# Block of convolution, retention, dilated attention, output projection and feed-forward layer

A Trainium2 kernel in Tile, and a series of changes to it. Each change is traced through the code, then its result is given.

The kernel projects the input into convolution, retention and attention branches, keeps the mixed rows in `mix_d`, applies `w_out`, and runs a feed-forward layer whose matrix products use seven half-size products. Every fp32 operand of these products is split into a high and a low part, written by ScalarE and by VectorE or GpSimd, and TensorE adds three matmuls per product in PSUM. While the attention units run, `fill()` advances the generator `early`, which multiplies mixes 0 to 4 by `w_out[d][:, 0:KA]` for four quarters of 512 columns and stores `xT` plus the sums in `part_d`. `ahead`, fired from `todo` by `tick()`, loads mixes 5 and 6 and the remaining `w_out` rows for `out_half`, through the same pools: `stage` "raw" with 3 slots, `actp` "act" with 8 and `wcp` "w" with 6. A tile gets its slot at its first write, tiles of one tag in code order, and keeps it until its last reader is done.

## The inputs

The reference program's inputs, by name, type and shape:

~~~text
x: float32 [1, 2048, 1024]
norm1_g: float32 [1, 1024]
w_in: float32 [1, 1024, 2816]
conv_w: float32 [1, 31, 256]
conv_b: float32 [1, 256]
conv_g: float32 [1, 256]
ret_g: float32 [1, 384]
q_g: float32 [1, 64]
k_g: float32 [1, 64]
w_out: float32 [1, 1024, 1024]
norm2_g: float32 [1, 1024]
w_ff1: float32 [1, 1024, 4096]
w_ff2: float32 [1, 4096, 1024]
rel_bias: float32 [32, 6]
~~~

## The kernel

This version passes the check below. Parts that the changes do not touch are left out, as marked.

~~~python
import math
from contextlib import ExitStack, nullcontext
import numpy as np
import concourse.bass as bass
from concourse import mybir
from concourse._compat import with_exitstack
F32 = mybir.dt.float32
F32R = mybir.dt.float32r
I32 = mybir.dt.int32
AF = mybir.ActivationFunctionType
ALU = mybir.AluOpType
AX = mybir.AxisListType
PSUM = bass.MemoryType.PSUM
DRAM = bass.MemoryType.DRAM
P = 128
D = 1024
KT = D // P
S = 2048
NT = S // P
FF = 4096
NF = FF // P
CONV = 256
TAPS = 31
HEADS = 6
W3 = 384
EPS = 1e-6
DILS = (1, 4, 16)
BIG = 1e30
TW = 384
HALF = 1024
GAP = 2
B3 = 6
MW = 1
LATE = 2
AHEAD = 2
WB = 6
UNITS = 24
LAST = 8
FIRST = 2
KA = 5
PIECES = 171
SLOTS = 190
SKIP = 4
CH = 512
@with_exitstack
def kernel_body(ctx, tc, x, xT, w_in, g1, g2, conv_w, conv_b, conv_g, ret_g, qk_g,
# ... lines 47 to 49 left out
    const = ctx.enter_context(tc.tile_pool(name="const", bufs=1))
    small = ctx.enter_context(tc.tile_pool(name="small", bufs=4))
    dram = ctx.enter_context(tc.tile_pool(name="dram", bufs=1, space=DRAM))
    qkT_d = [[dram.tile([P, 2, CH], F32, name=f"qkT_d{p}_{c}") for c in range(4)] for p in range(3)]
    v_d = dram.tile([S, W3], F32, name="v_d")
    ml_d = [dram.tile([S, 3, 4], F32, name=f"ml_d{p}") for p in range(3)]
    mix_d = [[dram.tile([P, HALF], F32, name=f"mix_d{k}_{h}") for h in range(2)] for k in range(KT)]
    band_d = dram.tile([HEADS * 3, P * TW], F32, name="band_d")
    part_d = [[dram.tile([P, HALF], F32, name=f"part_d{h}_{d}") for d in range(KT)] for h in range(2)]
    x1_d = [[dram.tile([P, HALF], F32, name=f"x1_d{h}_{d}") for d in range(KT)] for h in range(2)]
    NP = NF // 2
    hid_d = [[[dram.tile([P, 2, CH], F32, name=f"hid_d{h}_{j}_{n}") for n in range(3)] +
              [dram.tile([P, 1, CH], F32, name=f"hid_d{h}_{j}_3")] for j in range(NP)] for h in range(2)]
    w2s_d = [[dram.tile([P, 2, CH], F32, name=f"w2s_d{j}_{n}") for n in range(2)] for j in range(NP)]
    def load_const(src, shape, name):
        t = const.tile(shape, F32, name=name)
        nc.sync.dma_start(out=t[:], in_=src)
        return t
    ones = const.tile([P, 1], F32, name="ones")
    nc.vector.memset(ones[:], 1.0)
    g1t = load_const(g1, [P, KT], "g1t")
    rstd = const.tile([P, NT], F32, name="rstd")
    rhalf = const.tile([P, NT], F32, name="rhalf")
    power = const.tile([P, 1], F32, name="power")
    nc.vector.memset(power[:], -0.5)
    def rsqrt(y, x, n):
        nc.gpsimd.tensor_tensor(out=y, in0=x, in1=power[:].to_broadcast([P, n]), op=ALU.pow)
    def bc(ap, shape, axis):
        return ap.unsqueeze(axis).to_broadcast(shape)
    psA = ctx.enter_context(tc.tile_pool(name="psA", bufs=2, space=PSUM))
    consA = ctx.enter_context(tc.tile_pool(name="consA", bufs=1))
    stage = ctx.enter_context(tc.tile_pool(name="stage", bufs=3))
    proj = ExitStack()
    cv1 = proj.enter_context(tc.tile_pool(name="cv1", bufs=1))
    wp = proj.enter_context(tc.tile_pool(name="wp", bufs=48))
    hp = proj.enter_context(tc.tile_pool(name="hp", bufs=6))
    xp = proj.enter_context(tc.tile_pool(name="xp", bufs=2))
    first = ExitStack()
    rp = first.enter_context(tc.tile_pool(name="rp", bufs=2, side="right"))
    glu = ExitStack()
    cvw = glu.enter_context(tc.tile_pool(name="cvw", bufs=16, side="right"))
    cvp = glu.enter_context(tc.tile_pool(name="cvp", bufs=2, side="right"))
    def load_a(src, shape, name, pool=consA):
        t = pool.tile(shape, F32, name=name)
        nc.sync.dma_start(out=t[:], in_=src)
        return t
    w_load = [None]
    def split_weights(c0, n, pool, tag):
        hi, lo = [], []
        for k0 in range(0, KT, 2):
            raw = stage.tile([P, 2, 512], F32, tag="raw", name=f"wraw{c0}_{k0}")
            load = nc.sync.dma_start(out=raw[:, :, :n],
                                     in_=w_in[k0 * P:(k0 + 2) * P, c0:c0 + n].rearrange("(u p) c -> p u c", p=P))
            for u in range(2):
                k = k0 + u
                a = pool.tile([P, n], F32R, tag=tag, name=f"whi{c0}_{k}")
                b = pool.tile([P, n], F32R, tag=tag, name=f"wlo{c0}_{k}")
# ... lines 107 to 115 left out
    def behind_weights():
        return tc.issue_after(w_load[0].ins) if w_load[0] else nullcontext()
    def load_x(i, n=KT):
        xs = xp.tile([P, KT, P], F32, tag="xs", name="xs")
        with behind_weights():
            for k in range(0, KT, n):
                nc.sync.dma_start(out=xs[:, k:k + n, :], in_=xsrc[:, k:k + n, P * i:P * (i + 1)])
        return xs
    def load_xn(i):
        xn = cvp.tile([P, D], F32, tag="xn", name="xn", bufs=1)
        with behind_weights():
            nc.sync.dma_start(out=xn[:], in_=x[i * P:(i + 1) * P, :])
        return xn
    def split_x(xs, n=KT):
        hh = hp.tile([P, KT, P], F32R, tag="h", name="hh")
        hl = hp.tile([P, KT, P], F32R, tag="h", name="hl")
        for k in range(0, KT, n):
            ks = slice(k, k + n)
            nc.scalar.activation(out=hh[:, ks], in_=xs[:, ks], func=AF.Copy)
            nc.vector.tensor_tensor(out=hl[:, ks], in0=xs[:, ks], in1=hh[:, ks].bitcast(F32), op=ALU.subtract)
        return hh, hl
    def gemm(ps, hs, ws):
        hh, hl = hs
        wh, wl = ws
        for k in range(KT):
            for m, (a, b) in enumerate(((hh, wh), (hh, wl), (hl, wh))):
                nc.tensor.matmul(ps, a[:, k, :], b[k][:], start=(k == 0 and m == 0), stop=(k == KT - 1 and m == 2))
    def bias_bands(b):
        bands = stage.tile([33, TW], F32, tag="raw", name="bands")
        nc.sync.dma_start(out=bands[:], in_=bands_c[:, b, :])
        for h0 in range(0, HEADS, 2):
            bt = stage.tile([P, 2, TW], F32, tag="raw", name="bt")
            for u in range(2):
                pb = psA.tile([P, 512], F32, tag="c", name="pb", bufs=1)
                nc.tensor.matmul(pb[:, :TW], rb[:, h0 + u:h0 + u + 1].to_broadcast([33, P]), bands[:],
                                 start=True, stop=True)
                nc.scalar.activation(out=bt[:, u, :], in_=pb[:, :TW], func=AF.Copy)
            for u in range(2):
                nc.sync.dma_start(out=band_d[(h0 + u) * 3 + b].rearrange("(q w) -> q w", w=TW), in_=bt[:, u, :])
    x_first = [load_x(0, 4)]
    hq = {}
    def prefetch(i, n=KT):
        hq[i] = split_x(x_first.pop(0) if x_first else load_x(i), n)
# ... lines 159 to 170 left out
    rb = cv1.tile([33, HEADS], F32, name="rb")
# ... lines 172 to 182 left out
    st8 = cv1.tile([P, 2, 64], F32, name="st8")
    nc.vector.memset(st8[:], 0.0)
    def conv_chunk(c):
        cbuf = cbufs[c]
        accs = [cv1.tile([P, CH], F32, tag=f"acc{j}", name=f"acc{j}")[:] for j in range(2)]
# ... lines 188 to 200 left out
        pm = psA.tile([P, 512], F32, tag="c", name="pm", bufs=1)
        for j in range(2):
            sq = cv1.tile([P, CH], F32, tag="tc", name="sqc")[:]
# ... lines 204 to 207 left out
        ms = small.tile([P, 16], F32, tag="msc", name="msc", bufs=2)
        nc.vector.tensor_scalar(out=ms[:], in0=pm[:, 0:16], scalar1=EPS, scalar2=None, op0=ALU.add)
        rc = small.tile([P, 16], F32, tag="rc", name="rc", bufs=2)
# ... lines 211 to 213 left out
        for j in range(2):
            pr = psA.tile([P, 512], F32, tag="c", name="pr", bufs=1)
# ... lines 216 to 224 left out
            th = cv1.tile([P, CH], F32, tag="tc", name="thc")[:]
# ... lines 226 to 230 left out
    def conv_part(i):
        hs = hq[i]
        xn = xn_first[i] if i < 2 else load_xn(i)
        ms = small.tile([P, 1], F32, tag="ms1", name="ms")
# ... lines 235 to 239 left out
        ps = psA.tile([P, 512], F32, tag="mm", name="ps")
        gemm(ps[:], hs, w_conv)
        aa = cvp.tile([P, CONV], F32, tag="aa", name="aa")
        nc.scalar.activation(out=aa[:], in_=ps[:, 0:CONV], func=AF.Copy, scale=rhalf[:, i:i + 1])
        th = cvp.tile([P, CONV], F32, tag="th", name="th")
# ... lines 245 to 248 left out
        pt = psA.tile([P, 512], F32, tag="pt", name="ptc")
        for j in range(2):
            nc.tensor.transpose(pt[:, j * P:(j + 1) * P], aa[:, j * P:(j + 1) * P], ident[:])
        if i % 4 == 0:
            cbuf = cv1.tile([P, 2, TAPS - 1 + CH], F32, tag="cbuf", name="cbuf", bufs=2)
# ... lines 254 to 264 left out
    def retain(i):
        hs = hq[i]
        rs = rstd[:, i:i + 1]
        rt = rp.tile([P, 2, 2, 32], F32, tag="rt", name="rt")
        nc.sync.dma_start(out=rt[:], in_=rope_c[i * P:(i + 1) * P])
        ps = psA.tile([P, 512], F32, tag="mm", name="ps")
        gemm(ps[:, :W3], hs, w_ret[0])
        raw = rp.tile([P, W3], F32, tag="raw", name="rraw")
        nc.scalar.activation(out=raw[:], in_=ps[:, :W3], func=AF.Copy, scale=rs)
        qk = rp.tile([P, W3], F32, tag="rqk", name="rqk")
        tmp = rp.tile([P, W3], F32, tag="rtmp", name="rtmp")
# ... lines 276 to 285 left out
        ps = psA.tile([P, 512], F32, tag="mm", name="ps")
        gemm(ps[:, :W3], hs, w_ret[1])
        vv = rp.tile([P, W3], F32, tag="rv", name="rv")
# ... lines 289 to 292 left out
        ps = psA.tile([P, 512], F32, tag="mm", name="ps")
        gemm(ps[:, :W3], hs, w_ret[2])
        sg = rp.tile([P, W3], F32, tag="rg", name="rg")
        th = rp.tile([P, W3], F32, tag="rtmp", name="rth")
# ... lines 297 to 301 left out
        pt = psA.tile([P, 512], F32, tag="pt", name="ptr")
# ... lines 303 to 305 left out
        kT = rp.tile([P, 2, P], F32, tag="rkT", name="rkT", bufs=1)
        nc.scalar.activation(out=kT[:, 0, :], in_=pt[:, P:2 * P], func=AF.Copy)
        nc.scalar.activation(out=kT[0:64, 1, :], in_=pt[0:64, 3 * P:4 * P], func=AF.Copy)
        qm = rp.tile([P, HEADS, P], F32, tag="rqm", name="rqm", bufs=1)
# ... lines 310 to 313 left out
        if i > 0:
            qT = rp.tile([P, 2, P], F32, tag="rqT", name="rqT", bufs=1)
# ... lines 316 to 318 left out
        sm = rp.tile([P, HEADS, P], F32, tag="rsm", name="rsm", bufs=1)
        for a, (h0, h1, n) in enumerate(((0, 4, P), (4, 6, 64))):
            sp = psA.tile([P, 512], F32, tag="s", name="rsp")
# ... lines 322 to 325 left out
        if i > 0:
            sd = rp.tile([P, HEADS, 64], F32, tag="rtmp", name="rsd")
# ... lines 328 to 332 left out
        po = psA.tile([P, 512], F32, tag="o", name="rpo", bufs=1)
# ... lines 334 to 352 left out
        sq = rp.tile([P, W3], F32, tag="rtmp", name="rsq")
        nc.scalar.activation(out=sq[:], in_=po[:, :W3], func=AF.Square)
        ss = small.tile([P, HEADS], F32, tag="rss", name="rss")
# ... lines 356 to 358 left out
        rr = small.tile([P, HEADS], F32, tag="rrr", name="rrr")
        rsqrt(rr[:], ss[:], HEADS)
        nc.vector.tensor_tensor(out=rr[:], in0=rr[:], in1=decay[:, 1], op=ALU.mult)
        ro = rp.tile([P, W3], F32, tag="ro", name="ro", bufs=1)
# ... lines 363 to 367 left out
        pt = psA.tile([P, 512], F32, tag="pt", name="ptr2")
        for p in range(3):
            nc.tensor.transpose(pt[:, p * P:(p + 1) * P], ro[:, p * P:(p + 1) * P], ident[:])
        rm = rp.tile([P, 3, P], F32, tag="rm", name="rm", bufs=1)
# ... lines 372 to 379 left out
    def some_conv(n):
        while n and conv_work:
            with tc.issue_after(last[0].ins):
                if next(conv_work[0], "end") == "end":
                    conv_work.pop(0)
                else:
                    n -= 1
    conv_of = [conv_part(i) for i in range(NT)]
    ret_of = [retain(i) for i in range(NT)]
    def go(g, taps=0):
        next(g, None)
        some_conv(taps)
# ... lines 392 to 423 left out
    def att_weights(g):
        w_att.append(split_weights(1664 + g * W3, W3, wp, "w"))
# ... lines 426 to 448 left out
    qkp = second.enter_context(tc.tile_pool(name="qkp", bufs=2, reuse_waits="tile"))
    def att_part(i):
        hs = hq[i]
        qk = []
        ss = small.tile([P, 2 * HEADS], F32, tag="ssq", name="ssq")
        for s in range(2):
            ps = psA.tile([P, 512], F32, tag="mm", name="ps")
            gemm(ps[:, :W3], hs, w_att[s])
            raw = qkp.tile([P, W3], F32, tag="raw", name="raw", bufs=4)
            nc.scalar.activation(out=raw[:], in_=ps[:, :W3], func=AF.Copy, scale=rstd[:, i:i + 1])
            sq = qkp.tile([P, W3], F32, tag="sqq", name="sqq")
# ... lines 460 to 464 left out
        ms = small.tile([P, 12], F32, tag="ms12", name="ms12")
        nc.vector.tensor_scalar(out=ms[:], in0=ss[:], scalar1=1.0 / 64, scalar2=EPS,
                                op0=ALU.mult, op1=ALU.add)
        rq = small.tile([P, 12], F32, tag="rq", name="rq")
# ... lines 469 to 475 left out
        ps = psA.tile([P, 512], F32, tag="mm", name="ps")
        gemm(ps[:, :W3], hs, w_att[2])
        vt = qkp.tile([P, W3], F32, tag="vt", name="vt")
# ... lines 479 to 481 left out
        for s in range(2):
            pt = psA.tile([P, 512], F32, tag="pt", name="ptq")
            for p in range(3):
                nc.tensor.transpose(pt[:, p * P:(p + 1) * P], qk[s][:, p * P:(p + 1) * P], ident[:])
            tt = qkp.tile([P, 3, P], F32, tag="tt", name="tt")
# ... lines 487 to 506 left out
    skp = stk.enter_context(tc.tile_pool(name="skp", bufs=1, side="right", reuse_waits="tile"))
    qs = [skp.tile([P, S], F32R, name=f"qs{h}") for h in range(2)]
    khi = [skp.tile([P, S], F32R, name=f"khi{h}") for h in range(2)]
    klo = [skp.tile([P, S], F32R, name=f"klo{h}") for h in range(2)]
    tabp = stk.enter_context(tc.tile_pool(name="tabp", bufs=1, side="right", reuse_waits="tile"))
    def band_table(p, b, full):
        w = 2 * P if full else P
        t = tabp.tile([P, 2, w], F32, tag=f"tab{b}", name="tab")
        for h in range(2):
            src = band_d[(2 * p + h) * 3 + b][127:127 + P * (TW - 1)].rearrange("(q w) -> q w", w=TW - 1)
            nc.sync.dma_start(out=t[:, h, :], in_=src[:, 2 * P - w:2 * P])
        return t
    def load_tables(p):
        return [band_table(p, b, b < 2) for b in range(3)]
    def build(p, c, wait=0):
        cs = slice(c * CH, (c + 1) * CH)
        for h in range(2):
            raw = stage.tile([P, 2, CH], F32, tag="raw", name="qkraw")
            for u in range(2):
                nc.sync.dma_start(out=raw[u * 64:(u + 1) * 64], in_=qkT_d[p][c][h * 64:(h + 1) * 64])
            def parts(h=h, raw=raw):
                with tc.issue_after(last[0].ins):
                    nc.vector.tensor_copy(out=qs[h][:, cs], in_=raw[:, 0, :])
                    nc.vector.tensor_copy(out=khi[h][:, cs], in_=raw[:, 1, :])
                nc.gpsimd.tensor_tensor(out=qs[h][64:P, cs], in0=raw[64:P, 0, :],
                                        in1=qs[h][64:P, cs].bitcast(F32), op=ALU.subtract)
                nc.gpsimd.tensor_tensor(out=klo[h][:, cs], in0=raw[:, 1, :], in1=khi[h][:, cs].bitcast(F32),
                                        op=ALU.subtract)
            if wait:
                todo.append([wait, parts])
            else:
                parts()
# ... lines 539 to 555 left out
    lp = att.enter_context(tc.tile_pool(name="lp", bufs=4, side="right", reuse_waits="tile"))
    vp = att.enter_context(tc.tile_pool(name="vp", bufs=4, side="right", reuse_waits="tile"))
    actp = ctx.enter_context(tc.tile_pool(name="actp", bufs=8, reuse_waits="tile"))
    wcp = ctx.enter_context(tc.tile_pool(name="wcp", bufs=WB, reuse_waits="tile"))
    late = ExitStack()
    otp = late.enter_context(tc.tile_pool(name="otp", bufs=2, reuse_waits="tile"))
    cp = late.enter_context(tc.tile_pool(name="cp", bufs=2, reuse_waits="tile"))
    sel = cp.tile([12, 3, P], F32R, tag="sel", name="sel", bufs=1)
    selw = stage.tile([12, 3, P], F32, tag="raw", name="selw")
    nc.sync.dma_start(out=selw[:], in_=sel_c)
    nc.gpsimd.tensor_copy(out=sel[:], in_=selw[:])
    def halves(raw, u, on_pool=False):
        nc.scalar.activation(out=u[:, 0, :], in_=raw, func=AF.Copy)
        sub = nc.gpsimd if on_pool else nc.vector
        sub.tensor_tensor(out=u[:, 1, :], in0=raw, in1=u[:, 0, :].bitcast(F32), op=ALU.subtract)
    def load_mix(k, H, c, pool, wait=0):
        u = pool.tile([P, 2, CH], F32R, tag="act", name=f"mix{k}")
        raw = stage.tile([P, CH], F32, tag="raw", name="mixraw")
        nc.sync.dma_start(out=raw[:], in_=mix_d[k][H][:, c * CH:(c + 1) * CH])
        def behind():
            with tc.issue_after(last_exp[0].ins):
                halves(raw[:], u, True)
        if wait:
            todo.append([wait, behind])
        else:
            halves(raw[:], u)
        return u
    def load_wout(d, k0, k1):
        raw = stage.tile([P, k1 - k0, P], F32, tag="raw", name="woraw")
        nc.sync.dma_start(out=raw[:], in_=w_out[d][:, k0:k1])
        hi = wcp.tile([P, k1 - k0, P], F32R, tag="w", name="wohi")
        lo = wcp.tile([P, k1 - k0, P], F32R, tag="w", name="wolo")
        nc.scalar.activation(out=hi[:], in_=raw[:], func=AF.Copy)
        nc.vector.tensor_tensor(out=lo[:], in0=raw[:], in1=hi[:].bitcast(F32), op=ALU.subtract)
        return hi, lo
    turn = [0]
    last_exp = [None]
    def attend(tab, blocks, vt, mls, dst):
# ... lines 594 to 599 left out
        if one:
            sps = [psA.tile([P, 512], F32, tag=("s", "mm")[par], name="sp")] * 2
        else:
            sps = [psA.tile([P, 512], F32, tag=("s", "mm")[h], name="sp") for h in range(2)]
# ... lines 604 to 610 left out
        for h in range(2):
            sp = sps[h]
            o = h * 256 if one else 0
            for u, (qsl, ksl, keys) in enumerate(blocks):
                c0, n = o + u * step, len(keys) * P
                lt = lp.tile([P, 256], F32, tag="lt", name="lt", bufs=14)
# ... lines 617 to 623 left out
        if one:
            pts = [psA.tile([P, 512], F32, tag="pt", name="pt")] * 2
        else:
            pts = [psA.tile([P, 512], F32, tag="pt", name="pt") for _ in blocks]
        st = lp.tile([P, 8, P], F32, tag="st", name="st", bufs=2)
        place, users = {}, {}
        for u, (qsl, ksl, keys) in enumerate(blocks):
            nk = len(keys)
            for h in range(2):
                for c, kv in enumerate(keys):
                    q = (u * 2 + h) if one else h * nk + c
                    nc.tensor.transpose(pts[u][:, q * P:(q + 1) * P], lts[h, u][:, c * P:(c + 1) * P], ident[:])
                    place[u, h, c] = q if one else 4 * u + q
                    if h == 0:
                        users.setdefault(kv, []).append((u, c))
        for u, (qsl, ksl, keys) in enumerate(blocks):
            if u == 0 or not one:
                n = 4 if one else 2 * len(keys)
                src = pts[u][:, :n * P].rearrange("p (a q) -> p a q", q=P)
                if par if one else u == 0:
                    nc.scalar.activation(out=st[:, 4 * u:4 * u + n, :], in_=src, func=AF.Copy)
                else:
                    nc.vector.tensor_copy(out=st[:, 4 * u:4 * u + n, :], in_=src)
        yield
        po = psA.tile([P, 512], F32, tag="o", name="po", bufs=1)
        order = sorted(users, key=lambda kv: -len(users[kv]))
        for i, kv in enumerate(order):
            use = users[kv]
            u0, n = use[0][0], len(use)
            for h in range(2):
                a = [place[u, h, c] for u, c in use]
                mv = st[:, a[0], :] if n == 1 else st[:, a[0]:a[1] + 1:a[1] - a[0], :]
                nc.tensor.matmul(po[h * 64:(h + 1) * 64, u0 * P:(u0 + n) * P],
                                 vt[:, kv, h * 64:(h + 1) * 64], mv,
                                 start=(one or i == 0), stop=(one or i == len(order) - 1))
        pv = po[:, 0:2 * P].rearrange("p (u q) -> p u q", u=2)
        if one:
            nc.vector.tensor_copy(out=dst, in_=pv)
        else:
            nc.scalar.activation(out=dst, in_=pv, func=AF.Copy)
        yield
    def combine(p, g, oT):
        ml = cp.tile([P, 4, 3, 4], F32, tag="ml", name="mlq")
        nc.sync.dma_start(out=ml[:], in_=ml_d[p][g * CH:(g + 1) * CH].rearrange("(n k) b c -> k n b c", k=P))
        yield
        nm = ml[:, :, :, 0:2]
        mn = small.tile([P, 4, 2], F32, tag="mn", name="mn")
        nc.vector.tensor_reduce(out=mn[:], in_=nm.rearrange("p n b h -> p n h b"), axis=AX.X, op=ALU.min)
        e = small.tile([P, 4, 3, 2], F32, tag="e", name="e")
        for b in range(3):
            nc.vector.tensor_tensor(out=e[:, :, b, :], in0=mn[:], in1=nm[:, :, b, :], op=ALU.subtract)
        nc.scalar.activation(out=e[:], in_=e[:], func=AF.Exp)
        se = small.tile([P, 4, 3, 2], F32, tag="se", name="se")
        nc.vector.tensor_tensor(out=se[:], in0=e[:], in1=ml[:, :, :, 2:4], op=ALU.mult)
        den = small.tile([P, 4, 2], F32, tag="den", name="den")
# ... lines 679 to 682 left out
        whl = cp.tile([P, 4, 2, 6], F32R, tag="whl", name="whl")
        e6 = e[:].rearrange("p n b h -> p n (b h)")
        nc.scalar.activation(out=whl[:, :, 0, :], in_=e6, func=AF.Copy)
        nc.vector.tensor_tensor(out=whl[:, :, 1, :], in0=e6, in1=whl[:, :, 0, :].bitcast(F32), op=ALU.subtract)
        yield
        pt = psA.tile([P, 512], F32, tag="pt", name="ptw") if att_open else bank("ptw")
        for n in range(4):
            nc.tensor.transpose(pt[0:12, n * P:(n + 1) * P],
                                whl[:, n, :, :].bitcast(F32).rearrange("p a w -> p (a w)"), ident[:])
        wT = cp.tile([12, CH], F32R, tag="wT", name="wT", bufs=1)
        nc.scalar.activation(out=wT[:], in_=pt[0:12, :], func=AF.Copy)
        for b in range(3):
            pw = psA.tile([P, 512], F32, tag=("o", "pt")[b % 2], name="pw", bufs=(1, 2)[b % 2]) if att_open else bank("pw")
            nc.tensor.matmul(pw[:], sel[:, b, :], wT[:], start=True, stop=True)
            nc.vector.tensor_tensor(out=oT[b], in0=oT[b], in1=pw[:], op=ALU.mult)
        mo = cp.tile([P, CH], F32, tag="mo", name="mo")
        nc.gpsimd.tensor_tensor(out=mo[:], in0=oT[0], in1=oT[1], op=ALU.add)
        nc.gpsimd.tensor_tensor(out=mo[:], in0=mo[:], in1=oT[2], op=ALU.add)
        nc.sync.dma_start(out=mix_d[5 + p][g // 2][:, (g % 2) * CH:(g % 2 + 1) * CH], in_=mo[:])
    def tick():
        for x in todo:
            x[0] -= 1
        due = [x for x in todo if x[0] <= 0]
        todo[:] = [x for x in todo if x[0] > 0]
        for x in due:
            x[1]()
    def add_combine(delay, p, g, oT, gap=GAP):
        c = combine(p, g, oT)
        for n in range(3):
            todo.append([delay + n * gap, lambda: next(c, None)])
    flight = []
    early_mixes = [[], [], [], []]
    def early_mix(q, k):
        t = []
        def begin():
            t.append(stage.tile([P, CH], F32, tag="raw", name="mixraw"))
            nc.sync.dma_start(out=t[0][:], in_=mix_d[k][q // 2][:, q % 2 * CH:(q % 2 + 1) * CH])
        def end():
            u = actp.tile([P, 2, CH], F32R, tag="act", name=f"mix{k}")
            halves(t[0][:], u, True)
            early_mixes[q].append(u)
        return begin, end
    def early_outputs():
        for q in range(4):
            H, cs = q // 2, slice(q % 2 * CH, (q % 2 + 1) * CH)
            if q == 0:
                for k in range(KA):
                    begin, end = early_mix(q, k)
                    begin()
                    yield
                    end()
                    yield
                wo = load_wout(0, 0, KA)
                yield
            mix = early_mixes[q]
            for d in range(KT):
                mine = wo
                if d + 1 < KT or q < 3:
                    wo = load_wout((d + 1) % KT, 0, KA)
                begin, end = early_mix(q + 1, d - 3) if d >= 3 and q < 3 else (None, None)
                if begin:
                    begin()
                xt = lp.tile([P, CH], F32, tag="xe", name="xe", bufs=2)
                nc.sync.dma_start(out=xt[:], in_=xT[d * P:(d + 1) * P, q * CH:(q + 1) * CH])
                ps = psA.tile([P, CH], F32, tag="c", name="pe", bufs=1)
                for k in range(KA):
                    for m, (a, b) in enumerate(((0, 0), (0, 1), (1, 0))):
                        nc.tensor.matmul(ps[:], mine[a][:, k, :], mix[k][:, b, :], start=(k == 0 and m == 0),
                                         stop=(k == KA - 1 and m == 2))
                    if k == 3 and end:
                        end()
                    if k < KA - 1:
                        yield
                nc.vector.tensor_tensor(out=xt[:], in0=xt[:], in1=ps[:], op=ALU.add)
                nc.gpsimd.dma_start(out=part_d[H][d][:, cs], in_=xt[:])
                yield
    early = early_outputs()
    due = [-SKIP * 3 * PIECES]
    def fill():
        due[0] += PIECES
        if due[0] >= SLOTS:
            due[0] -= SLOTS
            next(early, None)
    def unit(u):
        head = flight.pop(0) if u is None or len(flight) == AHEAD else None
        if head:
            next(head)
            fill()
        if u:
            next(u)
            flight.append(u)
            fill()
        if head:
            next(head)
            fill()
    def attention(p):
        pc = slice(p * P, (p + 1) * P)
# ... lines 780 to 783 left out
        oT16 = otp.tile([P, S], F32, tag="o16", name="oT16", bufs=1)
        oT = [[otp.tile([P, HALF], F32, tag=f"o{b}", name=f"oT{b}") for b in range(2)] for _ in range(2)]
        ml16 = cp.tile([P, 16, 4], F32, tag="ml16", name="ml16")
        v16t = [None]
        def branch16(r0):
            if r0 % 4 == 0:
                v16t[0] = vp.tile([P, 4, P], F32, tag="v", name="v16")
# ... lines 791 to 800 left out
        def branch4(half, r, ml):
            m0 = 2 * half
            lo0 = max(m0 - 1, 0)
            vt = vp.tile([P, 4, P], F32, tag="v", name="v4")
# ... lines 805 to 818 left out
        def branch1(n, ml):
            n0 = max(n - 1, 0)
            half, nl = n // 8, n % 8
            vt = vp.tile([P, 4, P], F32, tag="v", name="v1")
# ... lines 823 to 834 left out
        def quarter(g):
            cs = slice(g % 2 * CH, (g % 2 + 1) * CH)
            return [oT[g // 2][0][:, cs], oT[g // 2][1][:, cs], oT16[:, g * CH:(g + 1) * CH]]
        if p:
            todo.append([1, lambda: build(p, 2)])
            todo.append([4, lambda: build(p, 3)])
        else:
            build(0, 3, B3)
        ml4 = [cp.tile([P, 2, 4, 4], F32, tag="ml4", name="ml4") for _ in range(2)]
        ml1 = [cp.tile([P, 8, 4], F32, tag="ml1", name="ml1") for _ in range(2)]
# ... lines 845 to 852 left out
        if p < 2:
            todo.append([3, lambda: build(p + 1, 0)])
        for r in range(4):
            branch4(1, r, ml4[1])
        for n in range(8, 16, 2):
            if p < 2 and n == 12:
                build(p + 1, 1)
            if n == 12:
# ... lines 861 to 863 left out
    def bank(name):
        turn[0] += 1
        tag = ("mm", "s", "pt", "o", "mm", "s", "pt", "c")[turn[0] % 8]
        return psA.tile([P, CH], F32, tag=tag, name=name, bufs=1 if tag in "oc" else 2)
    att_open = True
    mix0, wout0 = [[], []], []
    def ahead(k, d):
        if k is not None:
            for c in range(2):
                mix0[c].append(load_mix(k, 0, c, actp, MW))
        if d is not None:
            wout0.append(load_wout(d, KA, KT))
    for p in range(3):
        if p == 2:
            todo.append([17, lambda: ahead(5, None)])
            todo.append([19, lambda: ahead(6, None)])
            todo.append([21, lambda: ahead(None, 0)])
            todo.append([23, lambda: ahead(None, 1)])
            todo.append([24, lambda: ahead(None, 2)])
        attention(p)
    while flight:
        unit(None)
        tick()
    for _ in early:
        pass
# ... lines 889 to 891 left out
    ur = ctx.enter_context(tc.tile_pool(name="ur", bufs=UNITS, side="right", reuse_waits="tile"))
    tp = ctx.enter_context(tc.tile_pool(name="tp", bufs=2, side="right", reuse_waits="tile"))
    ul = None
    def unit4(pool, tag, name, dt=F32R):
        return pool.tile([P, 2, CH], dt, tag=tag, name=name)
    def mm3(ps, w, act, first, last, more=False):
        for m, (a, b) in enumerate(((0, 0), (0, 1), (1, 0))):
            nc.tensor.matmul(ps, w[a], act[b], start=(first and m == 0), stop=(last and m == 2),
                             skip_group_check=more)
    hl = lambda u, cs=slice(None): (u[:, 0, cs], u[:, 1, cs])
    rn = const.tile([P, NT], F32, name="rn")
    ops = {}
    x1 = {}
    ssums = {}
    def tt(eng, out, a, b, op):
        eng.tensor_tensor(out=out, in0=a, in1=b, op=op)
    def norm_sums(H, c):
        ssum = ssums.pop((H, c))
        pm = bank("pm2")
        for q in range(4):
            nc.tensor.matmul(pm[:, q:q + 1], ssum[:, q * P:(q + 1) * P], ones[:], start=True, stop=True)
        ms = small.tile([P, 4], F32, tag="ms4", name="ms4")
        nc.vector.tensor_scalar(out=ms[:], in0=pm[:, 0:4], scalar1=1.0 / D, scalar2=EPS,
                                op0=ALU.mult, op1=ALU.add)
        n = (2 * H + c) * 4
        rsqrt(rn[:, n:n + 4], ms[:], 4)
    rows = []
    def rows_of(H, c):
        pr = bank("pr2")
        for q in range(4):
            n = (2 * H + c) * 4 + q
            nc.tensor.matmul(pr[:, q * P:(q + 1) * P], rn[:, n:n + 1].to_broadcast([P, P]), ident[:],
                             start=True, stop=True)
        return pr
    def norm_rows(H, c):
        r = tp.tile([P, CH], F32, tag="ssum", name="rows")
        nc.scalar.activation(out=r[:], in_=rows_of(H, c)[:], func=AF.Copy)
        return r
    def normalise(H, c):
        pr = rows[c] if H else rows_of(H, c)
        for k in range(KT):
            xc = x1[H, k][:, c, :]
            nc.vector.scalar_tensor_tensor(out=xc, in0=xc, scalar=g2t[:, k:k + 1], in1=pr[:],
                                           op0=ALU.mult, op1=ALU.mult)
    def op_b(name, kp, raw):
        u = unit4(ul, "v", name) if name in ("T1", "T4") else unit4(ur, "u", name)
        halves(raw, u)
        ops[name, kp] = u
    def left_ops(H):
        for kp in range(4):
            op_b("B11", kp, x1[H, kp][:, 0, :])
            op_b("B21", kp, x1[H, kp + 4][:, 0, :])
    def act_sums(H, kp):
        lo, hi = x1[H, kp], x1[H, kp + 4]
        tt(nc.vector, lo[:, 0, :], lo[:, 1, :], lo[:, 0, :], ALU.subtract)
        t = ur.tile([P, CH], F32, tag="u", name="t2")
        tt(nc.vector, t[:], hi[:, 1, :], lo[:, 0, :], ALU.subtract)
        op_b("T2", kp, t[:])
        tt(nc.vector, lo[:, 1, :], hi[:, 1, :], lo[:, 1, :], ALU.subtract)
        tt(nc.vector, hi[:, 0, :], hi[:, 0, :], t[:], ALU.subtract)
    def right_ops(H, names):
        for name, h, c in (("T3", 0, 1), ("T1", 0, 0), ("T4", 4, 0), ("B22", 4, 1)):
            if name in names:
                for kp in range(4):
                    op_b(name, kp, x1[H, kp + h][:, c, :])
    def load_mixed(H, c, k, pool):
        u = unit4(pool, "act" if pool is actp else "u", f"mix{k}")
        raw = stage.tile([P, CH], F32, tag="raw", name="mixraw")
        nc.sync.dma_start(out=raw[:], in_=mix_d[k][H][:, c * CH:(c + 1) * CH])
        halves(raw[:], u)
        return u
    def ahead_of(n):
        while len(wouts) <= min(n + 2, 2 * KT - 1):
            wouts.append(load_wout(len(wouts) % KT, KA, KT))
        while len(x1s) <= min(n + 3, 2 * KT - 1) and (len(x1s) < KT or ul):
            H, d = divmod(len(x1s), KT)
            xt = unit4(ul, "v", "x1", F32) if H else unit4(ur, "u", f"x1_{d}", F32)
            nc.sync.dma_start(out=xt[:], in_=part_d[H][d][:].rearrange("p (c t) -> p c t", c=2))
            x1s.append(xt)
    x1s, wouts = [], wout0
    def out_half(H, mixes, steps):
        for d in range(KT):
            ahead_of(H * KT + d)
            wo, xt = wouts[H * KT + d], x1s[H * KT + d]
            if H == 0:
                x1[0, d] = xt
            for c in range(2):
                ps = bank("psc")
                if (d, c) in steps:
                    steps[d, c]()
                for k in range(KT - KA):
                    mm3(ps[:], (wo[0][:, k, :], wo[1][:, k, :]), hl(mixes[c][k]), k == 0, k == KT - KA - 1)
                tt(nc.vector, xt[:, c, :], xt[:, c, :], ps[:], ALU.add)
                if d == 0:
                    ssums[H, c] = tp.tile([P, CH], F32, tag="ssum", name=f"ssum{c}")
                    nc.scalar.activation(out=ssums[H, c][:], in_=xt[:, c, :], func=AF.Square)
                else:
                    sq = tp.tile([P, CH], F32, tag="sq", name="sq2", bufs=1)
                    nc.scalar.activation(out=sq[:], in_=xt[:, c, :], func=AF.Square)
                    tt(nc.gpsimd, ssums[H, c][:], ssums[H, c][:], sq[:], ALU.add)
            nc.gpsimd.dma_start(out=x1_d[H][d][:].rearrange("p (c t) -> p c t", c=2), in_=xt[:])
            for step in steps.get(d, ()):
                step()
    def open_late():
        while todo:
            tick()
        late.close()
        return ctx.enter_context(tc.tile_pool(name="ul", bufs=LAST, reuse_waits="tile"))
    def set_ul():
        nonlocal ul
        ul = open_late()
    mixes = [[], []]
    def more(k):
        return lambda: [mixes[c].append(load_mixed(1, c, k, ur)) for c in range(2)]
    for c in range(2):
        mix0[c].append(load_mix(7, 0, c, actp))
    out_half(0, mix0, {LATE: [set_ul], 3: [more(5)], 4: [more(6)], 5: [more(7)]})
    out_half(1, mixes, {(0, 1): lambda: norm_sums(0, 0), (1, 0): lambda: norm_sums(0, 1),
                        1: [lambda: normalise(0, 0), lambda: normalise(0, 1)], 2: [lambda: left_ops(0)],
                        **{kp + 3: [lambda kp=kp: act_sums(0, kp)] for kp in range(4)}})
    right_ops(0, ("T3", "T1", "T4", "B22"))
    def w2_sums(j):
        ra, rb = [ur.tile([P, 2, CH], F32, tag="u", name=n) for n in ("w2sa", "w2sb")]
        for u, t in enumerate((ra, rb)):
            f = 2 * j + u
            nc.sync.dma_start(out=t[:], in_=w_ff2[f * P:(f + 1) * P, :].rearrange("p (h c) -> p h c", h=2))
        for out, a, b, op in ((rb[:, 1], ra[:, 1], rb[:, 1], ALU.add), (ra[:, 1], ra[:, 0], ra[:, 1], ALU.subtract),
                              (ra[:, 0], rb[:, 1], ra[:, 0], ALU.subtract),
                              (rb[:, 0], rb[:, 0], ra[:, 0], ALU.subtract)):
            tt(nc.vector, out, a, b, op)
        for u, t in enumerate((ra, rb)):
            nc.sync.dma_start(out=w2s_d[j][u][:], in_=t[:])
    for H in range(2):
        def load_w1(f):
            raw = stage.tile([P, 2, CH], F32, tag="raw", name="w1raw")
            nc.sync.dma_start(out=raw[:], in_=w_ff1[f].rearrange("p (h k) c -> p h (k c)", h=2))
            return raw
        def op_a(name, raw):
            u = unit4(wcp, "w", name)
            halves(raw, u)
            return u
        def product(ps, a, name, first, last):
            for kp in range(4):
                mm3(ps, hl(a, slice(kp * P, (kp + 1) * P)), hl(ops[name, kp]), first and kp == 0, last and kp == 3,
                    not first)
        def first_half(ra):
            dt = unit4(actp, "act", "hidA", F32)
            et = unit4(actp, "act", "hidB", F32)
            xb = bank("psx")
            a11 = op_a("A11", ra[:, 0, :])
            product(xb[:], a11, "B11", True, True)
            nc.scalar.activation(out=et[:, 0, :], in_=xb[:], func=AF.Copy)
            return dt, et, xb
        def second_half(ra, dt, xb):
            product(xb[:], op_a("A12", ra[:, 1, :]), "B21", False, True)
            nc.scalar.activation(out=dt[:, 0, :], in_=xb[:], func=AF.Relu)
        def weight_sums(ra, rb):
            s12 = unit4(actp, "act", "s12", F32)
            s34 = unit4(actp, "act", "s34", F32)
            tt(nc.gpsimd, s12[:, 0, :], rb[:, 0, :], rb[:, 1, :], ALU.add)
            tt(nc.gpsimd, s12[:, 1, :], s12[:, 0, :], ra[:, 0, :], ALU.subtract)
            tt(nc.gpsimd, s34[:, 0, :], ra[:, 0, :], rb[:, 0, :], ALU.subtract)
            tt(nc.gpsimd, s34[:, 1, :], ra[:, 1, :], s12[:, 1, :], ALU.subtract)
            return s12, s34
        def pair(j, begun=None, loaded=None):
# ... lines 1057 to 1059 left out
            ra, rb, (s12, s34) = loaded
            dt, et, xb = begun or first_half(ra)
            yb = bank("psy")
            product(yb[:], op_a("S2", s12[:, 1, :]), "T2", True, True)
            tt(nc.vector, dt[:, 1, :], et[:, 0, :], yb[:], ALU.add)
            if not begun:
                second_half(ra, dt, xb)
            product(yb[:], op_a("S3", s34[:, 0, :]), "T3", False, True)
            tt(nc.vector, et[:, 1, :], et[:, 0, :], yb[:], ALU.add)
            if H == 0 and 0 < j < 14:
                for n in range(j - 1 + (j > 4) + (j > 8) + (j > 12), j + (j >= 4) + (j >= 8) + (j >= 12)):
                    w2_sums(n)
            zb = bank("psz")
            product(zb[:], op_a("S1", s12[:, 0, :]), "T1", True, True)
            tt(nc.vector, et[:, 1, :], et[:, 1, :], zb[:], ALU.add)
            product(yb[:], op_a("A22", rb[:, 1, :]), "T4", False, True)
            tt(nc.vector, et[:, 0, :], et[:, 0, :], yb[:], ALU.add)
            product(zb[:], op_a("S4", s34[:, 1, :]), "B22", False, True)
            tt(nc.vector, dt[:, 1, :], dt[:, 1, :], zb[:], ALU.add)
            for t in (et[:], dt[:, 1, :]):
                nc.scalar.activation(out=t, in_=t, func=AF.Relu)
            for t in (et, dt):
                nc.scalar.activation(out=t[:], in_=t[:], func=AF.Square)
            t12 = unit4(ur, "u", "t12", F32)
            nc.sync.dma_start(out=hid_d[H][j][1][:], in_=et[:])
            tt(nc.vector, t12[:, 0, :], dt[:, 1, :], dt[:, 0, :], ALU.subtract)
# ... lines 1086 to 1109 left out
        def load_acc():
            for d in range(KT):
                t = unit4(ul, "v", f"acc{d}", F32)
                nc.sync.dma_start(out=t[:], in_=x1_d[H][d][:].rearrange("p (c t) -> p c t", c=2))
                acc.append(t)
        def source(name, j):
            if name in ("A11", "A12", "A22"):
                f, h = 2 * j + int(name[2]) - 1, int(name[1]) - 1
                return w_ff2[f * P:(f + 1) * P, h * CH:(h + 1) * CH]
            n, u = {"S2": (0, 0), "S3": (0, 1), "S4": (1, 0), "S1": (1, 1)}[name] if name[0] == "S" else \
                {"B11": (0, 0), "T3": (0, 1), "B21": (1, 0), "B22": (1, 1), "T1": (2, 0), "T2": (2, 1),
                 "T4": (3, 0)}[name]
            return (w2s_d[j] if name[0] == "S" else hid_d[H][j])[n][:, u, :]
        def banks(tags):
            return [psA.tile([P, CH], F32, tag=t, name="pso", bufs=1 if t in "oc" else 2) for t in tags]
        def load_next():
            for d in range(KT):
                x1[1, d] = unit4(ur, "u", f"x1_{d}", F32)
                nc.sync.dma_start(out=x1[1, d][:], in_=x1_d[1][d][:].rearrange("p (c t) -> p c t", c=2))
        def left_next():
            for kp in range(4):
                for name, k in (("B11", kp), ("B21", kp + 4)):
                    op_b(name, kp, x1[1, k][:, 0, :])
# ... lines 1133 to 1137 left out
        for n, (an, bn, chain, dh, c, done) in enumerate((
# ... lines 1139 to 1145 left out
            for j in range(NP):
                pool, tag = (stage, "raw") if n == 0 and j < 7 else (ur, "u")
                raw = pool.tile([P, 2, CH], F32, tag=tag, name="ffraw")
# ... lines 1149 to 1225 left out
def kernel(**inputs):
# ... lines 1227 to 1231 left out
    args = [nc.dram_tensor(n, v.shape, mybir.dt.from_np(v.dtype), kind="ExternalInput").ap()
            for n, v in arrays.items()]
    out = nc.dram_tensor("outT", (D, S), F32, kind="ExternalOutput").ap()
# ... lines 1235 to 1239 left out
~~~

## The check

Each version is built for the chip and then run in the instruction-level simulator with its race detector on. The run must end, and the outputs must be finite and agree with the reference within bounds. A version can fail by a data race (a PSUM bank conflict among them), a semaphore race, a deadlock, NaN or inf, wrong values, a read of memory that it has not written, or a refusal by the build. The simulator fills memory that was never written with NaN and refuses most reads of bytes that still belong to an earlier tile. Tile gives a tile its slot at its first write; tiles of one tag take their slots in the order in which the code first writes them, while other ready work may be reordered; a deadlock over slots is found when the kernel is built.

## Change 1, to the kernel above

~~~diff
--- before.py
+++ after.py
@@ -767,7 +767,6 @@
         head = flight.pop(0) if u is None or len(flight) == AHEAD else None
         if head:
             next(head)
-            fill()
         if u:
             next(u)
             flight.append(u)
@@ -875,11 +874,11 @@
             wout0.append(load_wout(d, KA, KT))
     for p in range(3):
         if p == 2:
-            todo.append([17, lambda: ahead(5, None)])
-            todo.append([19, lambda: ahead(6, None)])
-            todo.append([21, lambda: ahead(None, 0)])
-            todo.append([23, lambda: ahead(None, 1)])
-            todo.append([24, lambda: ahead(None, 2)])
+            todo.append([18, lambda: ahead(5, None)])
+            todo.append([20, lambda: ahead(6, None)])
+            todo.append([23, lambda: ahead(None, 0)])
+            todo.append([25, lambda: ahead(None, 1)])
+            todo.append([28, lambda: ahead(None, 2)])
         attention(p)
     while flight:
         unit(None)
@@ -960,21 +959,14 @@
         nc.sync.dma_start(out=raw[:], in_=mix_d[k][H][:, c * CH:(c + 1) * CH])
         halves(raw[:], u)
         return u
-    def ahead_of(n):
-        while len(wouts) <= min(n + 2, 2 * KT - 1):
-            wouts.append(load_wout(len(wouts) % KT, KA, KT))
-        while len(x1s) <= min(n + 3, 2 * KT - 1) and (len(x1s) < KT or ul):
-            H, d = divmod(len(x1s), KT)
-            xt = unit4(ul, "v", "x1", F32) if H else unit4(ur, "u", f"x1_{d}", F32)
-            nc.sync.dma_start(out=xt[:], in_=part_d[H][d][:].rearrange("p (c t) -> p c t", c=2))
-            x1s.append(xt)
-    x1s, wouts = [], wout0
     def out_half(H, mixes, steps):
         for d in range(KT):
-            ahead_of(H * KT + d)
-            wo, xt = wouts[H * KT + d], x1s[H * KT + d]
+            wo = wout0[d] if H == 0 and d < len(wout0) else load_wout(d, KA, KT)
             if H == 0:
-                x1[0, d] = xt
+                xt = x1[0, d]
+            else:
+                xt = unit4(ul, "v", "x1", F32)
+                nc.sync.dma_start(out=xt[:], in_=part_d[1][d][:].rearrange("p (c t) -> p c t", c=2))
             for c in range(2):
                 ps = bank("psc")
                 if (d, c) in steps:
@@ -1005,6 +997,9 @@
         return lambda: [mixes[c].append(load_mixed(1, c, k, ur)) for c in range(2)]
     for c in range(2):
         mix0[c].append(load_mix(7, 0, c, actp))
+    for d in range(KT):
+        x1[0, d] = unit4(ur, "u", f"x1_{d}", F32)
+        nc.sync.dma_start(out=x1[0, d][:], in_=part_d[0][d][:].rearrange("p (c t) -> p c t", c=2))
     out_half(0, mix0, {LATE: [set_ul], 3: [more(5)], 4: [more(6)], 5: [more(7)]})
     out_half(1, mixes, {(0, 1): lambda: norm_sums(0, 0), (1, 0): lambda: norm_sums(0, 1),
                         1: [lambda: normalise(0, 0), lambda: normalise(0, 1)], 2: [lambda: left_ops(0)],
~~~

The change drops one `fill()` from `unit`, delays the five `ahead` entries, and replaces `ahead_of` with loads in and before `out_half`. Two things are to be checked: whether `out_half` pairs each `d` with its own `w_out` and `part_d` data, and whether the `wcp` and `actp` tiles of `early` can all get slots beside those that `ahead` holds for `out_half`.

`ahead` appends `load_wout` of 0, 1 and 2 in that order, so `wout0[d]`, taken only if `d < len(wout0)`, holds `w_out[d]`; otherwise `load_wout(d, KA, KT)` supplies it. `x1[0, d]` comes from `part_d[0][d]`, and the second half's `xt` from `part_d[1][d]`. The pairing holds.

`attend` covers 256 of 2048 queries for one of three dilations, so three head pairs make 72 units. Two `fill()` calls each, less the twelve of `SKIP`, give 132 * 171 // 190 = 118 pieces: eleven, then five per `d`, which ends in quarter 2 at `d` = 5. At one tick per unit, `mix5` is written after 108 pieces, quarter 3's `mix0` by piece 110, and `mix6` is due after 111.

Quarter 2's five mixes, two `mix5` and that `mix0` fill the eight "act" slots. Both `mix6` wait, and quarter 3's `mix1` behind them. Their three unread `mixraw` tiles hold all three "raw" slots, so `woraw` for `w_out[6]` and `w_out[7]` never loads, whatever `wcp` has free. Without it the `d` = 7 matmuls never run, and only they release quarter 2's mixes.

Verdict: it deadlocks.

Result: the version deadlocked.

~~~text
DeadlockException: Deadlock detected!
Tile mix6_10384 (needed by I-10486, InstActivation from kernel.py::568) is waiting for a slot of tag 'act' of pool 'actp' (bufs=8); all of that tag's slots are held by mix0_10448, mix0_9026, mix1_9284, mix2_9472, mix3_9700, mix4_9847, mix5_10260, mix5_10263.
Tile woraw_10624 (needed by I-10625, InstDMACopy from kernel.py::585) is waiting for a slot of tag 'raw' of pool 'stage' (bufs=3); all of that tag's slots are held by mixraw_10385, mixraw_10388, mixraw_10533.
Tile xe_10850 (needed by I-10851, InstDMACopy from kernel.py::746) is waiting for a slot of tag 'xe' (without tag= or offset=, a tile's tag is its name) of pool 'lp' (bufs=2); all of that tag's slots are held by xe_10790, xe_10821.
[cut]
~~~

## Change 2, to the kernel above

~~~diff
--- before.py
+++ after.py
@@ -38,7 +38,7 @@
 LAST = 8
 FIRST = 2
 KA = 5
-PIECES = 171
+PIECES = 160
 SLOTS = 190
 SKIP = 4
 CH = 512
@@ -711,46 +711,21 @@
         for n in range(3):
             todo.append([delay + n * gap, lambda: next(c, None)])
     flight = []
-    early_mixes = [[], [], [], []]
-    def early_mix(q, k):
-        t = []
-        def begin():
-            t.append(stage.tile([P, CH], F32, tag="raw", name="mixraw"))
-            nc.sync.dma_start(out=t[0][:], in_=mix_d[k][q // 2][:, q % 2 * CH:(q % 2 + 1) * CH])
-        def end():
-            u = actp.tile([P, 2, CH], F32R, tag="act", name=f"mix{k}")
-            halves(t[0][:], u, True)
-            early_mixes[q].append(u)
-        return begin, end
     def early_outputs():
         for q in range(4):
             H, cs = q // 2, slice(q % 2 * CH, (q % 2 + 1) * CH)
-            if q == 0:
-                for k in range(KA):
-                    begin, end = early_mix(q, k)
-                    begin()
-                    yield
-                    end()
-                    yield
-                wo = load_wout(0, 0, KA)
-                yield
-            mix = early_mixes[q]
+            mix = [load_mix(k, H, q % 2, actp, 1) for k in range(KA)]
+            wos = [load_wout(0, 0, KA)]
             for d in range(KT):
-                mine = wo
-                if d + 1 < KT or q < 3:
-                    wo = load_wout((d + 1) % KT, 0, KA)
-                begin, end = early_mix(q + 1, d - 3) if d >= 3 and q < 3 else (None, None)
-                if begin:
-                    begin()
+                if d + 1 < KT:
+                    wos.append(load_wout(d + 1, 0, KA))
                 xt = lp.tile([P, CH], F32, tag="xe", name="xe", bufs=2)
                 nc.sync.dma_start(out=xt[:], in_=xT[d * P:(d + 1) * P, q * CH:(q + 1) * CH])
                 ps = psA.tile([P, CH], F32, tag="c", name="pe", bufs=1)
                 for k in range(KA):
                     for m, (a, b) in enumerate(((0, 0), (0, 1), (1, 0))):
-                        nc.tensor.matmul(ps[:], mine[a][:, k, :], mix[k][:, b, :], start=(k == 0 and m == 0),
+                        nc.tensor.matmul(ps[:], wos[d][a][:, k, :], mix[k][:, b, :], start=(k == 0 and m == 0),
                                          stop=(k == KA - 1 and m == 2))
-                    if k == 3 and end:
-                        end()
                     if k < KA - 1:
                         yield
                 nc.vector.tensor_tensor(out=xt[:], in0=xt[:], in1=ps[:], op=ALU.add)
@@ -875,11 +850,11 @@
             wout0.append(load_wout(d, KA, KT))
     for p in range(3):
         if p == 2:
-            todo.append([17, lambda: ahead(5, None)])
-            todo.append([19, lambda: ahead(6, None)])
-            todo.append([21, lambda: ahead(None, 0)])
-            todo.append([23, lambda: ahead(None, 1)])
-            todo.append([24, lambda: ahead(None, 2)])
+            todo.append([18, lambda: ahead(5, None)])
+            todo.append([20, lambda: ahead(6, None)])
+            todo.append([23, lambda: ahead(None, 0)])
+            todo.append([25, lambda: ahead(None, 1)])
+            todo.append([28, lambda: ahead(None, 2)])
         attention(p)
     while flight:
         unit(None)
@@ -960,21 +935,14 @@
         nc.sync.dma_start(out=raw[:], in_=mix_d[k][H][:, c * CH:(c + 1) * CH])
         halves(raw[:], u)
         return u
-    def ahead_of(n):
-        while len(wouts) <= min(n + 2, 2 * KT - 1):
-            wouts.append(load_wout(len(wouts) % KT, KA, KT))
-        while len(x1s) <= min(n + 3, 2 * KT - 1) and (len(x1s) < KT or ul):
-            H, d = divmod(len(x1s), KT)
-            xt = unit4(ul, "v", "x1", F32) if H else unit4(ur, "u", f"x1_{d}", F32)
-            nc.sync.dma_start(out=xt[:], in_=part_d[H][d][:].rearrange("p (c t) -> p c t", c=2))
-            x1s.append(xt)
-    x1s, wouts = [], wout0
     def out_half(H, mixes, steps):
         for d in range(KT):
-            ahead_of(H * KT + d)
-            wo, xt = wouts[H * KT + d], x1s[H * KT + d]
+            wo = wout0[d] if H == 0 and d < len(wout0) else load_wout(d, KA, KT)
             if H == 0:
-                x1[0, d] = xt
+                xt = x1[0, d]
+            else:
+                xt = unit4(ul, "v", "x1", F32)
+                nc.sync.dma_start(out=xt[:], in_=part_d[1][d][:].rearrange("p (c t) -> p c t", c=2))
             for c in range(2):
                 ps = bank("psc")
                 if (d, c) in steps:
@@ -982,6 +950,8 @@
                 for k in range(KT - KA):
                     mm3(ps[:], (wo[0][:, k, :], wo[1][:, k, :]), hl(mixes[c][k]), k == 0, k == KT - KA - 1)
                 tt(nc.vector, xt[:, c, :], xt[:, c, :], ps[:], ALU.add)
+                if d == 0 and H == 1 and c == 1:
+                    pass
                 if d == 0:
                     ssums[H, c] = tp.tile([P, CH], F32, tag="ssum", name=f"ssum{c}")
                     nc.scalar.activation(out=ssums[H, c][:], in_=xt[:, c, :], func=AF.Square)
@@ -1005,6 +975,9 @@
         return lambda: [mixes[c].append(load_mixed(1, c, k, ur)) for c in range(2)]
     for c in range(2):
         mix0[c].append(load_mix(7, 0, c, actp))
+    for d in range(KT):
+        x1[0, d] = unit4(ur, "u", f"x1_{d}", F32)
+        nc.sync.dma_start(out=x1[0, d][:], in_=part_d[0][d][:].rearrange("p (c t) -> p c t", c=2))
     out_half(0, mix0, {LATE: [set_ul], 3: [more(5)], 4: [more(6)], 5: [more(7)]})
     out_half(1, mixes, {(0, 1): lambda: norm_sums(0, 0), (1, 0): lambda: norm_sums(0, 1),
                         1: [lambda: normalise(0, 0), lambda: normalise(0, 1)], 2: [lambda: left_ops(0)],
~~~

The change lowers `PIECES`, loads each quarter's mixes in `early_outputs` through `load_mix` with a wait of 1, delays the `ahead` entries, and replaces `ahead_of` with direct loads. Two things are to be checked: whether each `mix[k]` is written by its deferred `halves` before the matmuls that read it, and whether the `stage` "raw" tiles can rotate through three slots with those readers deferred.

The first piece of a quarter runs from the five `load_mix` calls to the `yield` after the `k` = 0 matmuls. With a wait of 1, `load_mix` only puts `behind` into `todo`, and a later `tick()` runs it. So the three matmuls that read `mix[0]` stand in the code before the `halves` that writes it. Dependencies follow the code's order of accesses: nothing writes `mix[0]` ahead of these reads, and the write is made to wait for them.

The same piece asks for "raw" tiles in this order: five `mixraw`, then the `woraw` of `w_out[0]` and that of `w_out[1]`. `stage` has three slots, and the first three `mixraw` take them, each read only by its own `halves`. The `halves` of `mix[0]` waits for the matmuls, and those of `mix[1]` and `mix[2]` stand behind it, since "act" tiles are first written in code order.

The fourth `mixraw` therefore gets no slot, and the `woraw` of `w_out[0]` is two places behind it. `wos[0]` is never written, the matmuls that read it never start, and the circle is closed. The `xe` tiles of `d` = 0 and 1 stay held too, so `d` = 2 finds neither slot free.

Verdict: it deadlocks.

Result: the version deadlocked.

~~~text
DeadlockException: Deadlock detected!
Tile xe_7045 (needed by I-7046, InstDMACopy from kernel.py::723) is waiting for a slot of tag 'xe' (without tag= or offset=, a tile's tag is its name) of pool 'lp' (bufs=2); all of that tag's slots are held by xe_6802, xe_6932.
Tile mixraw_6785 (needed by I-6786, InstDMACopy from kernel.py::574) is waiting for a slot of tag 'raw' of pool 'stage' (bufs=3); all of that tag's slots are held by mixraw_6776, mixraw_6779, mixraw_6782.
Tile tab_9472 (needed by I-9473, InstDMACopy from kernel.py::517) is waiting for a slot of tag 'tab2' of pool 'tabp' (bufs=1); all of that tag's slots are held by tab_7913.
Tile tab_9469 (needed by I-9470, InstDMACopy from kernel.py::517) is waiting for a slot of tag 'tab1' of pool 'tabp' (bufs=1); all of that tag's slots are held by tab_7910.
[cut]
~~~

## Change 3, to the kernel above

~~~diff
--- before.py
+++ after.py
@@ -875,11 +875,11 @@
             wout0.append(load_wout(d, KA, KT))
     for p in range(3):
         if p == 2:
-            todo.append([17, lambda: ahead(5, None)])
-            todo.append([19, lambda: ahead(6, None)])
-            todo.append([21, lambda: ahead(None, 0)])
-            todo.append([23, lambda: ahead(None, 1)])
-            todo.append([24, lambda: ahead(None, 2)])
+            todo.append([18, lambda: ahead(5, None)])
+            todo.append([20, lambda: ahead(6, None)])
+            todo.append([23, lambda: ahead(None, 0)])
+            todo.append([25, lambda: ahead(None, 1)])
+            todo.append([28, lambda: ahead(None, 2)])
         attention(p)
     while flight:
         unit(None)
@@ -960,25 +960,16 @@
         nc.sync.dma_start(out=raw[:], in_=mix_d[k][H][:, c * CH:(c + 1) * CH])
         halves(raw[:], u)
         return u
-    def ahead_of(n):
-        while len(wouts) <= min(n + 2, 2 * KT - 1):
-            wouts.append(load_wout(len(wouts) % KT, KA, KT))
-        while len(x1s) <= min(n + 3, 2 * KT - 1) and (len(x1s) < KT or ul):
-            H, d = divmod(len(x1s), KT)
-            xt = unit4(ul, "v", "x1", F32) if H else unit4(ur, "u", f"x1_{d}", F32)
-            nc.sync.dma_start(out=xt[:], in_=part_d[H][d][:].rearrange("p (c t) -> p c t", c=2))
-            x1s.append(xt)
-    x1s, wouts = [], wout0
     def out_half(H, mixes, steps):
         for d in range(KT):
-            ahead_of(H * KT + d)
-            wo, xt = wouts[H * KT + d], x1s[H * KT + d]
+            wo = wout0[d] if H == 0 and d < len(wout0) else load_wout(d, KA, KT)
             if H == 0:
-                x1[0, d] = xt
+                xt = x1[0, d]
+            else:
+                xt = unit4(ul, "v", "x1", F32)
+                nc.sync.dma_start(out=xt[:], in_=part_d[1][d][:].rearrange("p (c t) -> p c t", c=2))
             for c in range(2):
                 ps = bank("psc")
-                if (d, c) in steps:
-                    steps[d, c]()
                 for k in range(KT - KA):
                     mm3(ps[:], (wo[0][:, k, :], wo[1][:, k, :]), hl(mixes[c][k]), k == 0, k == KT - KA - 1)
                 tt(nc.vector, xt[:, c, :], xt[:, c, :], ps[:], ALU.add)
@@ -1005,6 +996,9 @@
         return lambda: [mixes[c].append(load_mixed(1, c, k, ur)) for c in range(2)]
     for c in range(2):
         mix0[c].append(load_mix(7, 0, c, actp))
+    for d in range(KT):
+        x1[0, d] = unit4(ur, "u", f"x1_{d}", F32)
+        nc.sync.dma_start(out=x1[0, d][:], in_=part_d[0][d][:].rearrange("p (c t) -> p c t", c=2))
     out_half(0, mix0, {LATE: [set_ul], 3: [more(5)], 4: [more(6)], 5: [more(7)]})
     out_half(1, mixes, {(0, 1): lambda: norm_sums(0, 0), (1, 0): lambda: norm_sums(0, 1),
                         1: [lambda: normalise(0, 0), lambda: normalise(0, 1)], 2: [lambda: left_ops(0)],
~~~

The change delays the `ahead` entries, replaces `ahead_of` with direct loads, and removes the lookup of `steps[d, c]` from `out_half`. Two things are to be checked: whether the `wcp` tiles of `early` and of `ahead` can all get slots in the order written, and whether the columns of `rn` that `normalise(0, 0)` and `normalise(0, 1)` use through `rows_of` are written first.

`attend` covers 256 of 2048 queries for one of three dilations, so three head pairs make 72 units, and three `fill()` calls each make 216. Twelve are skipped and 190 more carry all 171 pieces, so `early` is complete at call 202, in unit 69. At one tick per unit, the first `ahead` entry that loads weights, `[23, ...]`, follows unit 71. All `w` tiles of `early` thus come first in `wcp` and are freed by its own matmuls; those of `ahead` then find slots.

`rn` is a `const` tile, and the printed code writes it only through `rsqrt(rn[:, n:n + 4], ms[:], 4)` in `norm_sums`. For `H` = 0 the calls are the lambdas under the keys `(0, 1)` and `(1, 0)` of the second `out_half`. The remaining lookup, `steps.get(d, ())`, uses integers only, so neither lambda is ever called.

Key 1 is still found. After `d` = 1 of that half, `normalise(0, 0)` calls `rows_of(0, 0)`, whose first matmul takes `rn[:, 0:1]` as an operand. Columns 0 to 7 have had no writer, so TensorE reads unwritten SBUF. The check does not allow such a read.

Verdict: it reads memory that it has not written, or goes out of bounds.

Result: the version read memory that it had not written, or went out of bounds.

~~~text
RuntimeError: Attempt to read data for sbuf tensor rn_11056 (id: 1557) accessed memory that's uninitialized
~~~

## Change 4, to the kernel above

~~~diff
--- before.py
+++ after.py
@@ -875,11 +875,11 @@
             wout0.append(load_wout(d, KA, KT))
     for p in range(3):
         if p == 2:
-            todo.append([17, lambda: ahead(5, None)])
-            todo.append([19, lambda: ahead(6, None)])
-            todo.append([21, lambda: ahead(None, 0)])
-            todo.append([23, lambda: ahead(None, 1)])
-            todo.append([24, lambda: ahead(None, 2)])
+            todo.append([18, lambda: ahead(5, None)])
+            todo.append([20, lambda: ahead(6, None)])
+            todo.append([23, lambda: ahead(None, 0)])
+            todo.append([25, lambda: ahead(None, 1)])
+            todo.append([28, lambda: ahead(None, 2)])
         attention(p)
     while flight:
         unit(None)
@@ -960,21 +960,14 @@
         nc.sync.dma_start(out=raw[:], in_=mix_d[k][H][:, c * CH:(c + 1) * CH])
         halves(raw[:], u)
         return u
-    def ahead_of(n):
-        while len(wouts) <= min(n + 2, 2 * KT - 1):
-            wouts.append(load_wout(len(wouts) % KT, KA, KT))
-        while len(x1s) <= min(n + 3, 2 * KT - 1) and (len(x1s) < KT or ul):
-            H, d = divmod(len(x1s), KT)
-            xt = unit4(ul, "v", "x1", F32) if H else unit4(ur, "u", f"x1_{d}", F32)
-            nc.sync.dma_start(out=xt[:], in_=part_d[H][d][:].rearrange("p (c t) -> p c t", c=2))
-            x1s.append(xt)
-    x1s, wouts = [], wout0
     def out_half(H, mixes, steps):
         for d in range(KT):
-            ahead_of(H * KT + d)
-            wo, xt = wouts[H * KT + d], x1s[H * KT + d]
+            wo = wout0[d] if H == 0 and d < len(wout0) else load_wout(d, KA, KT)
             if H == 0:
-                x1[0, d] = xt
+                xt = x1[0, d]
+            else:
+                xt = unit4(ul, "v", "x1", F32)
+                nc.sync.dma_start(out=xt[:], in_=part_d[1][d][:].rearrange("p (c t) -> p c t", c=2))
             for c in range(2):
                 ps = bank("psc")
                 if (d, c) in steps:
@@ -982,6 +975,8 @@
                 for k in range(KT - KA):
                     mm3(ps[:], (wo[0][:, k, :], wo[1][:, k, :]), hl(mixes[c][k]), k == 0, k == KT - KA - 1)
                 tt(nc.vector, xt[:, c, :], xt[:, c, :], ps[:], ALU.add)
+                if d == 0 and H == 1 and c == 1:
+                    pass
                 if d == 0:
                     ssums[H, c] = tp.tile([P, CH], F32, tag="ssum", name=f"ssum{c}")
                     nc.scalar.activation(out=ssums[H, c][:], in_=xt[:, c, :], func=AF.Square)
@@ -1005,6 +1000,9 @@
         return lambda: [mixes[c].append(load_mixed(1, c, k, ur)) for c in range(2)]
     for c in range(2):
         mix0[c].append(load_mix(7, 0, c, actp))
+    for d in range(KT):
+        x1[0, d] = unit4(ur, "u", f"x1_{d}", F32)
+        nc.sync.dma_start(out=x1[0, d][:], in_=part_d[0][d][:].rearrange("p (c t) -> p c t", c=2))
     out_half(0, mix0, {LATE: [set_ul], 3: [more(5)], 4: [more(6)], 5: [more(7)]})
     out_half(1, mixes, {(0, 1): lambda: norm_sums(0, 0), (1, 0): lambda: norm_sums(0, 1),
                         1: [lambda: normalise(0, 0), lambda: normalise(0, 1)], 2: [lambda: left_ops(0)],
~~~

The change delays the five `ahead` entries, replaces `ahead_of` with eight `x1` loads before `out_half` and per-`d` loads inside it, and adds a `pass`. Two things are to be checked: whether the `wcp` and `actp` tiles of `early` and `ahead` can all get slots in the order written, and whether the `ahead` entries have filled `mix0` and `wout0` before `out_half` indexes them.

`attend` covers 256 of 2048 queries for one of three dilations: 24 units per head pair, 72 in all, 216 `fill()` calls. Twelve are skipped and 190 carry the 171 pieces, so `early` is complete in unit 69. Quarter 3's mixes are all written by piece 130, and its last `load_wout` is in piece 162. At one tick per unit, `ahead(5, None)` fires after unit 66, at piece 163. Five mixes, two `mix5` and one `mix6` make eight "act" tiles; the second `mix6` waits only for piece 167, whose weights are already requested. The `ahead` weights start after unit 71, behind every `wcp` tile of `early`.

Ticks 18 and 20 lie within the 24 of `attention(2)`, and the deferred `halves` come one tick later. `mix0[c]` therefore holds 5 and 6, written, when 7 is appended, as `mixes[c][k]` requires. `wout0` grows in the order 0, 1, 2 under the guard `d < len(wout0)`. The entry of 28 outlasts 24 + 2 ticks and runs in `open_late`, after `d` = 2 has loaded its own weights; no later `d` indexes it.

Verdict: it passes the check.

Result: the version passed the check.

## Change 5, on top of change 4

~~~diff
--- before.py
+++ after.py
@@ -38,7 +38,7 @@
 LAST = 8
 FIRST = 2
 KA = 5
-PIECES = 171
+PIECES = 160
 SLOTS = 190
 SKIP = 4
 CH = 512
@@ -975,8 +975,6 @@
                 for k in range(KT - KA):
                     mm3(ps[:], (wo[0][:, k, :], wo[1][:, k, :]), hl(mixes[c][k]), k == 0, k == KT - KA - 1)
                 tt(nc.vector, xt[:, c, :], xt[:, c, :], ps[:], ALU.add)
-                if d == 0 and H == 1 and c == 1:
-                    pass
                 if d == 0:
                     ssums[H, c] = tp.tile([P, CH], F32, tag="ssum", name=f"ssum{c}")
                     nc.scalar.activation(out=ssums[H, c][:], in_=xt[:, c, :], func=AF.Square)
~~~

The change lowers `PIECES` from 171 to 160, so `fill` advances `early` less often, and deletes a branch that held only `pass`. Two things are to be checked: whether every `part_d` write of `early` is issued before the `x1` loads read it, and whether the `wcp` and `actp` tiles that `early` still has to write can get slots once `ahead` has taken its own.

The last `part_d` write of `early` is in piece 171: eleven pieces, then five for each of 32 pairs of `q` and `d`. `attend` covers 256 of 2048 queries for one of three dilations, so there are 72 units and 216 `fill()` calls. Less the twelve of `SKIP`, they give 204 * 160 // 190 = 171 pieces. The loop `for _ in early` stands behind them and ahead of the `x1` loads, so every write precedes its read in the code.

Quarter 3's mixes are written by piece 130. At one tick per unit, `ahead(5, None)` fires after unit 66, which is 194 calls and 182 * 160 // 190 = 153 pieces, so `early` needs no further "act" slot. Five mixes, two `mix5` and one `mix6` fill eight. The second `mix6` keeps one "raw" slot and waits for quarter 3's `d` = 7 matmuls; `w_out[7]`, in piece 162, passes through the other two.

The first `ahead` weights come after unit 71, at 197 * 160 // 190 = 165 pieces. All `wcp` tiles of `early` stand before them and are freed by its own matmuls.

Verdict: it passes the check.

Result: the version passed the check.

## Change 6, on top of change 4

~~~diff
--- before.py
+++ after.py
@@ -884,8 +884,6 @@
     while flight:
         unit(None)
         tick()
-    for _ in early:
-        pass
     att_open = False
     att.close()
     stk.close()
@@ -975,8 +973,6 @@
                 for k in range(KT - KA):
                     mm3(ps[:], (wo[0][:, k, :], wo[1][:, k, :]), hl(mixes[c][k]), k == 0, k == KT - KA - 1)
                 tt(nc.vector, xt[:, c, :], xt[:, c, :], ps[:], ALU.add)
-                if d == 0 and H == 1 and c == 1:
-                    pass
                 if d == 0:
                     ssums[H, c] = tp.tile([P, CH], F32, tag="ssum", name=f"ssum{c}")
                     nc.scalar.activation(out=ssums[H, c][:], in_=xt[:, c, :], func=AF.Square)
~~~

The change deletes the loop that drains `early` after the last `unit(None)`, and a branch that held only `pass`. Two things are to be checked: whether the `wcp` and `actp` tiles of `early` and `ahead` can all get slots in the order written, and whether the `fill()` calls in `unit` alone carry `early` through its last `part_d` write before `out_half` uses that data.

`early` has 171 pieces: eleven to load quarter 0, then five for each of 32 pairs of `q` and `d`. Quarter 3's "act" tiles are all written by piece 130 and the last `load_wout` is in piece 162. `attend` covers 256 of 2048 queries for one of three dilations, so there are 24 units per head pair, each with three `fill()` calls. At one tick per unit, `ahead(5, None)` fires after unit 66: 194 calls, less twelve skipped, times 171 // 190, are 163 pieces. Both tags thus serve `early` first. Its five mixes with `mix5` twice and `mix6` once make eight; the ninth waits for piece 167, which needs no new "act", "w" or "raw" slot. The `wcp` loads of `ahead` start after unit 71.

All 72 units make 216 calls, the two `unit(None)` calls at the end included. The 171st piece needs 12 + 190 = 202 of them and falls in unit 69. That piece issues the final add and the `nc.gpsimd.dma_start` into `part_d[1][7]`, and only a bare `yield` follows. The deleted loop had no instruction left to issue, and the `x1` loads come later in the code.

Verdict: it passes the check.

Result: the version passed the check.
